# A change to a kernel

A Trainium2 kernel in raw Bass. Each change is traced through the code before it is run; then its result is given, and at the end why.

## The inputs

From the reference program:

~~~python
D_MODEL = 2048
BATCH = 1
SEQ = 256
DEPTH = 1
HEAD_DIM = 128
N_ATTN_HEADS = 8
ATTN_WIDTH = N_ATTN_HEADS * HEAD_DIM
N_CONV_GROUPS = 8
CONV_CH = N_CONV_GROUPS * HEAD_DIM
MIX_WIDTH = ATTN_WIDTH + CONV_CH
IN_COLS = 3 * ATTN_WIDTH + 2 * CONV_CH
CONV_K = 31
MOBA_BLOCK = 256
MOBA_TOPK = 3
Q_CHUNK = 128
D_FF = -(-8 * D_MODEL // (3 * 256)) * 256
N_MOD = 6
RMS_EPS = 1e-6
LN_EPS = 1e-5
NEG_INF = -1e30
CHUNK = 64
N_META = 16
D_ATTN = D_MODEL // 2
ATTN_HEADS = D_ATTN // HEAD_DIM
POOL_WINDOWS = (2, 4, 8, 16)
N_POOL_GROUPS = len(POOL_WINDOWS)
D_POOL = D_MODEL // 2
POOL_GROUP_DIM = D_POOL // N_POOL_GROUPS
D_FF_2 = 11 * D_MODEL // 4
CONV_WIDTH = 3
Q_BLOCK = 128
EPS = 1e-6
SPLIT_SIZES = (D_ATTN, D_ATTN, D_ATTN, ATTN_HEADS, D_POOL, D_MODEL, D_MODEL)
SPLIT_IDX = tuple(int(i) for i in np.cumsum(SPLIT_SIZES)[:-1])
D_IN = sum(SPLIT_SIZES)
F_OFF = 3 * D_ATTN
_drawn_inputs = setup_inputs
def setup_inputs(seed=0):
    out = dict(first_inputs(seed))
    for name, value in second_inputs(seed + 1).items():
        if name != "x":
            out[name + "_2"] = value
    return out
def setup_inputs(seed=0):
    import zlib
    import numpy as np
    out = dict(_drawn_inputs(seed))
    spreads = {}
    factors = {'mix_pre_g': 7.378,
     'mix_post_g': 7.185,
     'conv_b': 4.908,
     'conv_ln_g': 7.377,
     'conv_ln_b': 8.0,
     'ffn_pre_g': 5.957,
     'ffn_post_g': 7.903,
     'mix_pre_g_2': 3.217,
     'mix_post_g_2': 11.642,
     'ffn_pre_g_2': 9.057,
     'ffn_conv_b_2': 21.383,
     'ffn_post_g_2': 65.15}
    for name, (base, spread) in spreads.items():
        noise = np.random.default_rng([zlib.crc32(name.encode()), seed]).standard_normal(out[name].shape)
        drawn = base * np.exp(spread * noise) if base else spread * noise
        out[name] = __import__('jax').numpy.asarray(drawn.astype(out[name].dtype))
    for name, factor in factors.items():
        out[name] = (out[name] * factor).astype(out[name].dtype)
    return out
~~~

## The kernel

This version passes the check below. Parts that the changes do not touch are left out, as marked.

~~~python
import concourse.bass as bass
from concourse import mybir
from contextlib import ExitStack, contextmanager
D = 2048
KT = D // 128
SEQ, META = 256, 16
ALL = SEQ + META
LIVE0 = META - 2
LIVE = ALL - LIVE0
HD, HEADS = 128, 8
DA = HD * HEADS
AT = DA // 128
CONV_K = 31
F = 5632
FT = F // 128
CHUNK = 512
NCHUNK = F // CHUNK
# ... lines 18 to 20 left out
RING = 4
# ... lines 22 to 27 left out
FFN_HALVES = NCHUNK * 24
HALVES = 112 + FFN_HALVES + 2 + 64 + 96 + 2 + 32 + FFN_HALVES
POOL_X = [kt % 3 != 2 and kt < KT - 1 for kt in range(KT)]
ADA_ROW = [(2, a) for a in range(KT)] + [(3 + r // 3, 3 * b + r % 3) for b in range(4) for r in range(6)] \
    + [(3 + r // 4, 12 + r % 4) for r in range(8)] + [(5, a) for a in range(KT)]
ADA_RING = 4
# ... lines 34 to 40 stand in the diff
        self.c, self.i, self.per, self.c0 = start, None, 0, 0
    def enter(self, i, per):
        self.i, self.per, self.c0 = i, per, self.c
    def leave(self, trips):
        assert self.c - self.c0 == self.per, (self.c - self.c0, self.per)
        self.c, self.i = self.c0 + self.per * trips, None
    def at(self, mult=1, add=0):
        base = self.c * mult + add
        return base if self.i is None or not self.per else self.i * (self.per * mult) + base
    def div(self, d, mult, add):
        base = (self.c // d) * mult + add
        if self.i is None or not self.per:
            return base
        assert self.per % d == 0
        return self.i * (self.per // d * mult) + base
    def mod(self, d):
        assert self.i is None or self.per % d == 0
        return self.c % d
    def next(self, n=1, mult=1, add=0):
        self.c += n
        return self.at(mult, add)
class Banks:
    def __init__(self):
        self.had, self.pair, self.read = [Count(), Count()], 0, None
# ... lines 65 to 69 left out
        b, self.read = self.bank(), self.had[self.pair].at(1, 2)
# ... lines 71 to 79 left out
def loop(eng, trips, *counts):
    flat = []
    for c, per in counts:
        if isinstance(c, Banks):
            flat += [(c.had[0], (per + 1) // 2), (c.had[1], per // 2)]
        else:
            flat.append((c, per))
    counts = flat
    with eng.Fori(0, trips) as i:
        for c, per in counts:
            c.enter(i, per)
        yield i
    for c, _ in counts:
        c.leave(trips)
def ds(start, size=1):
    return bass.ds(start, size)
def build(nc, x, c, ada_w, ada_b, mix_pre_g, mix_post_g, w_in, conv_w, conv_b, conv_ln_g, conv_ln_b,
# ... lines 97 to 102 left out
    with ctx:
        base = (nc.sbuf_base + 31) // 32 * 32
        sizes = dict(raw=RING * 4096, hi=RING * 4096, lo=RING * 4096, xt=KT * ALL * 4,
                     hhi=KT * ALL * 4, hlo=KT * ALL * 4, r1=KT * ALL * 4, r2=38400, r3=40960)
        at, region = 0, {}
# ... lines 108 to 120 left out
        def sem(name):
            return ctx.enter_context(nc.semaphore(name))
# ... lines 123 to 132 left out
        y1 = place("y1", "hhi", 0, [128, KT, ALL])
# ... lines 134 to 147 left out
        acc_b = place("acc_b", "r2", 27136, [128, D])
# ... lines 149 to 165 left out
        ada_raw = place("ada_raw", "r3", 0, [128, ADA_RING, D])
        acc = place("acc", "r3", ADA_RING * 8192, [128, D])
# ... lines 168 to 180 left out
        mask = sb("mask", [128, QSUM])
# ... lines 182 to 185 left out
        cact = sb("cact", [128, KT])
# ... lines 187 to 201 left out
        C_GP = C_GA + D
# ... lines 203 to 208 left out
        consts = sem("consts")
        tr_done = sem("tr_done")
        tr_copied = sem("tr_copied")
        cact_ready = sem("cact_ready")
# ... lines 213 to 222 stand in the diff
        coef_ready = sem("coef_ready")
        sq_ready = sem("sq_ready")
        sq_used = sem("sq_used")
# ... lines 226 to 231 left out
        h_ready = sem("h_ready")
# ... lines 233 to 235 left out
        y_zero = sem("y_zero")
# ... lines 237 to 241 left out
        s_done = sem("s_done")
        v_done = sem("v_done")
        soft = sem("soft")
# ... lines 245 to 268 left out
        def _(sp):
            halves = Count()
            def half(src):
                slot = halves.mod(RING)
                sp.wait_ge(lo_ready, halves.at(1, 1))
                sp.dma_start(raw[:, slot], src).then_inc(raw_loaded[slot], 16)
# ... lines 275 to 286 left out
            for part in (1, 0):
                with loop(sp, 4, (pre, 4)) as i:
                    rows = [sp.snap(i * 512 + n * 128) for n in range(4)]
                    for n in range(4):
                        slot = pre.mod(4)
# ... lines 292 to 309 left out
            def ffn(gate, up, up0, down):
                for n in range(2):
                    k_tiles(gate, 0, n * 256, D)
                for n in range(2):
                    k_tiles(up, 0, up0 + n * 256, D)
                with loop(sp, NCHUNK - 1, (halves, 24)) as i:
                    gates = [sp.snap(i * CHUNK + CHUNK + n * 256) for n in range(2)]
                    rows = sp.snap(i * CHUNK)
                    ups = [sp.snap(i * CHUNK + up0 + CHUNK + n * 256) for n in range(2)]
                    for col in gates:
                        k_tiles(gate, 0, col, D)
                    down_rows(down, rows)
                    for col in ups:
                        k_tiles(up, 0, col, D)
                down_rows(down, (NCHUNK - 1) * CHUNK)
# ... lines 325 to 327 left out
            for n in range(2):
                slot = halves.mod(RING)
                sp.wait_ge(lo_ready, halves.at(1, 1))
                sp.dma_start(raw[:, slot].rearrange("p t n -> p (t n)").rearrange("p (t n) -> p t n", n=128),
                             w_in_2[1024 * n:1024 * n + 1024, C_F:C_F + 128].rearrange("(t p) n -> p t n", p=128))\
                  .then_inc(raw_loaded[slot], 16)
# ... lines 334 to 365 left out
        def _(gp):
            gp.memset(ident[:, :], 0.0).then_inc(consts, 1)
            gp.memset(ones[:, :], 1.0).then_inc(consts, 1)
            gp.memset(eps[:, 0:1], 1e-6).then_inc(consts, 1)
            gp.memset(eps[:, 1:2], 1e-5).then_inc(consts, 1)
            gp.wait_ge(consts, 4)
            gp.affine_select(out=ident[:, :], in_=ident[:, :], compare_op=ALU.not_equal, fill=1.0,
                             base=0, pattern=[[-1, 128]], channel_multiplier=1).then_inc(consts, 1)
            gp.memset(mask[:, :], 0.0).then_inc(consts, 1)
            gp.wait_ge(consts, 6)
            m = mask[:, 0:512].rearrange("p (j k) -> p j k", j=2)
            gp.affine_select(out=m, in_=m, compare_op=ALU.is_ge, fill=NEG, base=0,
                             pattern=[[128, 2], [-1, SEQ]], channel_multiplier=1).then_inc(consts, 1)
            def ada_load(a):
                slot, (part, kt) = ADA_SLOT[a], ADA_ROW[a]
# ... lines 381 to 387 stand in the diff
                for kt in range(KT):
                    if POOL_X[kt]:
                        gp.wait_ge(y_scaled, n * KT + kt + 1)
                        gp.tensor_tensor(xt[:, kt, cols], xt[:, kt, cols], src[:, kt, cols], ALU.add).then_inc(x_added, 1)
            def sum_squares(before, width):
                for kt in range(KT):
                    gp.wait_ge(sq_ready, before + kt + 1)
                    if kt == 0:
                        gp.tensor_copy(rstd[:, 0:width], sq[:, 0, 0:width]).then_inc(sq_used, 1)
                    else:
                        gp.wait_ge(sq_used, before + kt)
                        gp.tensor_tensor(rstd[:, 0:width], rstd[:, 0:width], sq[:, kt % 2, 0:width], ALU.add)\
                          .then_inc(sq_used, 1)
# ... lines 401 to 428 stand in the diff
            gp.memset(mask[:, :], 0.0).then_inc(consts, 1)
            gp.memset(u2[:, :, 0:META], 0.0).then_inc(pads, 1)
            gp.memset(lf[0][:, 0:256], 0.0).then_inc(pads, 1)
            gp.memset(lf[1][:, 0:256], 0.0).then_inc(pads, 1)
            gp.wait_ge(consts, 8)
            for j in range(3):
                m = mask[0:QT, QO[j]:QO[j] + QW[j]]
                gp.affine_select(out=m, in_=m, compare_op=ALU.is_ge, fill=NEG, base=LIVE0 + QT * j,
                                 pattern=[[-1, QW[j]]], channel_multiplier=1).then_inc(consts, 1)
            gp.tensor_scalar(pick[:, :], ident[0:HEADS, 0:HEADS], -1.0 / SCALE, 0.0, ALU.mult, ALU.add)\
              .then_inc(consts, 1)
            gp.wait_ge(consts, 12)
            with loop(gp, 4) as i:
                gp.wait_ge(s_done, i * 2 + HEADS)
                for o in range(2):
                    gp.tensor_copy(sel[:, o, :], pick[:, ds(i * 2 + o)].to_broadcast([HEADS, QT]))\
# ... lines 445 to 447 left out
            gp.wait_ge(h_ready, 4 * KT)
            gp.memset(y[:, :, SB], 0.0).then_inc(y_zero, 1)
# ... lines 450 to 452 left out
        def _(act):
            halves, done, banks = Count(), Count(RING), Banks()
            def convert():
                if halves.i is None and halves.c >= HALVES:
                    return
                slot = halves.mod(RING)
                act.wait_ge(raw_loaded[slot], halves.div(RING, 16, 16))
                act.wait_ge(half_used, halves.at(1, 1))
                act.activation(w_hi[:, slot], raw[:, slot], ACT.Copy).then_inc(hi_ready, 1)
# ... lines 462 to 487 left out
            def copied(out_ap, in_ap):
                act.wait_ge(tr_done, seen.next())
                act.activation(out_ap, in_ap, ACT.Copy).then_inc(tr_copied, 1)
# ... lines 491 to 494 left out
            act.activation(cact[:, :], ccol, ACT.Silu).then_inc(cact_ready, 1)
# ... lines 496 to 505 left out
            def square(src, cols, kt):
                if sqs.c >= 2:
                    act.wait_ge(sq_used, sqs.at(1, -1))
# ... lines 509 to 518 left out
            def squares_of_sums(src, cols, first, n_halves):
                for o in range(2):
                    act.wait_ge(bank_free[first + o], banks.read)
                    square(src, cols, n_halves + o)
            def root(width, n=D, summed=None):
                if summed is None:
                    act.wait_ge(sq_used, sqs.at())
                else:
                    act.wait_ge(sum_ready, summed)
                act.activation(stat[:, 0:width], bank[:, B_N, 0:width], ACT.Sqrt, scale=1.0 / n,
                               bias=eps[:, 0:1] if n == D else eps[:, 1:2]).then_inc(root_ready, 1)
            def h_tile(kt, cols, shift=None):
                act.wait_ge(term_ready, terms.next())
                if shift is None:
                    act.activation(h_hi[:, kt, cols], y[:, kt, cols], ACT.Copy).then_inc(h_hi_ready, 1)
# ... lines 534 to 539 left out
            cens = Count()
            squares(xt, SB)
            act.wait_ge(consts, 5)
            root(SEQ)
            act.wait_ge(mod_ready, 2)
            for kt in range(KT):
# ... lines 546 to 562 stand in the diff
                        for o in range(2):
                            act.wait_ge(bank_free[2 + o], banks.free())
                            act.activation(sigg[:, o], bank[:, b + o, 0:SEQ], ACT.Sigmoid).then_inc(bank_free[b + o], 1)
                done.next(4)
                banks.close()
            vs, masked, pts, outs = Count(), Count(), Count(), Count()
            def exps(sm, tiles, v_parts):
                act.wait_ge(v_done, vs.next())
                for dst, src in v_parts:
                    act.activation(dst, src, ACT.Copy).then_inc(v_copied, 1)
                act.wait_ge(p_masked, masked.next())
                for rows, o, w, j in tiles:
                    act.activation(sm[0:rows, o:o + w], sm[0:rows, o:o + w], ACT.Exp, bias=mx[0:rows, j:j + 1],
                                   accum_out=rs[0:rows, j:j + 1]).then_inc(p_exp, 1)
            def copy_pt(parts):
                act.wait_ge(pt_done, pts.next())
                for dst, src in parts:
                    act.activation(dst, src, ACT.Copy).then_inc(pt_copied, 1)
            def round_out(a_hi, head, width):
                act.wait_ge(o_done, outs.next())
                act.activation(a_hi[:, ds(head), 0:width], bank[:, B_P:B_P + 1, 0:width], ACT.Copy).then_inc(o_hi, 1)
            def attend(n, pair, sm, exp_tiles, v_parts, pt_parts, a_hi, width):
                if n == 4:
                    copy_pt(pt_parts)
                if n == 5:
                    round_out(a_hi, pair * 2, width)
                    act.wait_ge(v_done, vs.at(1, 1))
                if n in (2, 6):
                    exps(sm, exp_tiles, v_parts)
                if n == 8:
                    copy_pt(pt_parts)
                if n == 9:
                    round_out(a_hi, pair * 2 + 1, width)
# ... lines 596 to 602 stand in the diff
                    if pair is not None:
                        attend1(n, pair)
                    if n in (5, 8, 11):
                        act.wait_ge(half_used, done.next(4))
                        b = banks.close()
# ... lines 608 to 620 stand in the diff
                    attend1(n, 3)
                if n == 8:
                    attend1(9, 3)
                if 1 <= n <= 8:
                    act.wait_ge(half_used, done.next(1))
                    b = banks.close()
# ... lines 627 to 635 stand in the diff
                    root(SEQ, DA)
                    for t in range(AT):
                        act.wait_ge(ln_term, t + 1)
                        act.activation(cv[:, t, :], cv[:, t, :], ACT.Silu, bias=lnb[:, t:t + 1]).then_inc(ln_silu, 1)
                        act.wait_ge(ln_silu, t + 1)
                        act.activation(c_hi[:, t, SB], cv[:, t, :], ACT.Copy).then_inc(mix_hi, 1)
            done.next(8)
            for _ in range(8):
                banks.close()
            for j in range(8):
                convert()
                convert()
                if j:
                    squares_of_sums(y1, SB, b, 2 * j - 2)
# ... lines 650 to 657 left out
            taps, gelus, hids = Count(), Count(), Count()
            def gate1(i, b, t):
                for o in range(2):
                    act.activation(sg[:, t + o], bank[:, b + o, 0:SEQ], ACT.Silu).then_inc(bank_free[b + o], 1)
            def up1(i, b, t):
                for o in range(2):
                    act.wait_ge(bank_free[b + o], banks.read)
                    act.activation(hid_hi[:, t + o], hid[:, t + o], ACT.Copy).then_inc(hid_hi_ready, 1)
            def tap(dst, i, b, t, first):
                for o in range(2):
                    ch = i * 4 + (t + o + first)
                    act.activation(dst[:, t + o:t + o + 1, :], bank[:, b + o:b + o + 1, 0:SEQ], ACT.Identity,
                                   scale=pcol[:, 4, ds(ch)], bias=pcol[:, 3, ds(ch)]).then_inc(tap_ready, 1)
            def gate2(i, b, t):
                tap(sg, i, b, t, 0)
                for o in range(2):
                    act.wait_ge(bank_free[b + o], banks.read)
                    act.activation(sg[:, t + o], sg[:, t + o], ACT.Gelu_apprx_tanh).then_inc(gelu_ready, 1)
            def up2(i, b, t):
                tap(va, i, b, t, FT)
# ... lines 678 to 700 stand in the diff
                    if j:
                        squares_of_sums(y, SB, b, 2 * j - 2)
                    done.next(1)
# ... lines 704 to 710 stand in the diff
            def forget_gates(step):
                if step == 0:
                    act.wait_ge(half_used, done.next(2))
                    act.wait_ge(mod_ready, 6)
# ... lines 715 to 720 left out
                if step == 2:
                    act.activation(sc_in[:, :], sc_in[:, :], ACT.Exp, scale=-1.0).then_inc(f_step, 1)
                if step == 3:
                    act.activation(sc_in[:, :], sc_in[:, :], ACT.Ln, bias=1.0).then_inc(f_step, 1)
            every = slice(0, ALL)
            attend2 = lambda n, pair: attend(
# ... lines 727 to 756 left out
            def gate(dst, bias, tile):
                b = banks.close()
                for o in range(2):
                    act.activation(dst[:, o:o + 1], bank[:, b + o:b + o + 1, 0:LIVE], ACT.Sigmoid,
                                   bias=bias[:, ds(tile + o)]).then_inc(bank_free[b + o], 1)
            for n in range(10):
# ... lines 763 to 767 left out
                if 1 <= n <= 8:
                    act.wait_ge(d_ready, n)
                    act.activation(d_hi[:, n - 1], sq[:, (n - 1) % 2, 0:LIVE], ACT.Copy).then_inc(d_hi_ready, 1)
# ... lines 771 to 775 left out
            for g in range(4):
# ... lines 777 to 780 left out
                for o in range(2):
                    t = 2 * g + o
                    act.wait_ge(d_lo_ready if t < 2 else pl_lo_ready, AT if t < 2 else t - 1)
                    act.activation(sq[:, t % 2, 0:LIVE], bank[:, b + o, 0:LIVE], ACT.Copy, scale=pscale[:, t:t + 1])\
                       .then_inc(bank_free[b + o], 1)
                    act.wait_ge(bank_free[b + o], banks.read)
                    act.activation(pl_hi[:, t], sq[:, t % 2, 0:LIVE], ACT.Copy).then_inc(pl_hi_ready, 1)
            def mix(body):
                skip(2, 1)
                for o in range(2):
                    act.wait_ge(m_ready, ms.next())
                    act.activation(m_hi[:, ds(body * 2 + o)], gp_s[:, o:o + 1], ACT.Copy).then_inc(m_hi_ready, 1)
            with loop(act, 7, (halves, 12), (done, 12), (banks, 4), (ms, 2)) as i:
                mix(i)
                for n in range(2):
# ... lines 796 to 798 left out
                    if n == 1:
                        act.wait_ge(m_lo_ready, ms.at())
# ... lines 801 to 810 left out
            for b in range(4):
                act.wait_ge(bank_free[b], banks.had[b // 2].at(1, 1))
# ... lines 813 to 825 left out
            out_tiles(b, 14)
            squares_of_sums(y2, ST, b, 14)
            root(LIVE, summed=3)
# ... lines 829 to 835 stand in the diff
                   .then_inc(last_copied, 1)
        @block.vector
        def _(dve):
            halves, done, banks = Count(), Count(RING), Banks()
            def convert():
                if halves.i is None and halves.c >= HALVES:
                    return
                slot = halves.mod(RING)
                dve.wait_ge(hi_ready, halves.at(1, 1))
                dve.tensor_tensor(w_lo[:, slot], raw[:, slot], fp(w_hi[:, slot]), ALU.subtract).then_inc(lo_ready, 1)
                halves.next()
            def group(n=4):
                for _ in range(n):
# ... lines 849 to 865 left out
            def clear(dst):
                dve.memset(dst[:, :], 0.0).then_inc(acc_zero, 1)
                dve.wait_ge(acc_zero, zeros.next())
            def finish(part):
                dve.wait_ge(ada_sum, parts_done.next())
                dve.tensor_tensor(mod[:, part], bank[:, B_N, 496:512], adab[:, KT * part:KT * part + KT], ALU.add)\
                   .then_inc(mod_ready, 1)
            def mod_rows(dst, i):
                for n in range(4):
                    dve.wait_ge(pre_loaded[n], pre.div(4, 16, 16))
                    dve.wait_ge(pre_used, pre.at(1, 4))
                    dve.scalar_tensor_tensor(out=dst[:, :], in0=ada_pre[:, n], scalar=cact[:, ds(i * 4 + n)],
                                             in1=dst[:, :], op0=ALU.mult, op1=ALU.add).then_inc(pre_used, 1)
                    pre.next()
            def shift_term(kt):
                dve.scalar_tensor_tensor(out=y[:, ds(kt), SB], in0=xt[:, ds(kt), SB], scalar=coef[:, 0, ds(kt)],
                                         in1=rstd[:, 0:SEQ].rearrange("p (a n) -> p a n", a=1),
                                         op0=ALU.mult, op1=ALU.mult).then_inc(term_ready, 1)
            roots, hs, ys = (Count() for _ in range(3))
            def inverse(width):
                dve.wait_ge(root_ready, roots.at(1, 1))
# ... lines 887 to 892 left out
            def h_rest(kt, cols, shift=None):
                dve.wait_ge(h_hi_ready, hs.next())
                if shift is None:
                    dve.tensor_tensor(h_lo[:, kt, cols], y[:, kt, cols], fp(h_hi[:, kt, cols]), ALU.subtract)\
                       .then_inc(h_ready, 1)
# ... lines 898 to 908 left out
            def residual(src, cols, scale):
                width = cols.stop - cols.start
                def add(kt):
                    if POOL_X[kt]:
                        return
                    dve.wait_ge(y_scaled, ys.at(1, kt + 1))
                    dve.tensor_tensor(xt[:, kt, cols], xt[:, kt, cols], src[:, kt, cols], ALU.add).then_inc(x_ready, 1)
                for kt in range(KT):
                    dve.scalar_tensor_tensor(out=src[:, kt, cols], in0=src[:, kt, cols], scalar=scale[:, kt:kt + 1],
                                             in1=rstd[:, 0:width], op0=ALU.mult, op1=ALU.mult).then_inc(y_scaled, 1)
                    if kt:
                        add(kt - 1)
                add(KT - 1)
                ys.next(KT)
                n = ys.c // KT
                dve.wait_ge(x_ready, n * (KT - sum(POOL_X)))
                dve.wait_ge(x_added, n * sum(POOL_X))
            dve.wait_ge(cact_ready, 1)
# ... lines 927 to 934 left out
            dve.scalar_tensor_tensor(out=coef[:, 0], in0=mod[:, 1], scalar=1.0, in1=g_mix1,
                                     op0=ALU.add, op1=ALU.mult).then_inc(coef_ready, 1)
# ... lines 937 to 950 left out
            dve.wait_ge(h_ready, KT)
            dve.memset(upad[:, :, 0:CONV_K - 1], 0.0).then_inc(conv_step, 1)
            steps = Count(1)
            def conv(t, first, last):
                def u(j):
                    return upad[:, ds(t), j:j + SEQ]
                w = lambda j: cwt[:, ds(t), j]
                dst = (cv[:, ds(t), :], cvb[:, :].rearrange("p (a n) -> p a n", a=1))
                for j in range(first, last):
                    if j in (0, 1, CONV_K):
                        dve.wait_ge(conv_step, steps.at())
                    else:
                        dve.wait_ge(conv_step, steps.at(1, -1))
                    if j == 0:
                        op = dve.tensor_scalar(dst[0], u(0), w(0), cb[:, ds(t)], ALU.mult, ALU.add)
                    elif j == 1:
                        op = dve.tensor_scalar(dst[1], u(1), w(1), None, ALU.mult)
                    elif j < CONV_K:
                        op = dve.scalar_tensor_tensor(out=dst[j % 2], in0=u(j), scalar=w(j), in1=dst[j % 2],
                                                      op0=ALU.mult, op1=ALU.add)
                    else:
# ... lines 972 to 988 stand in the diff
                a = banks.close()
                for o in range(2):
# ... lines 991 to 1012 stand in the diff
            def softmax_max(sm, parts, tiles, rows):
                dve.wait_ge(s_done, scored.next())
                for o, w, src in parts:
                    dve.scalar_tensor_tensor(out=sm[0:rows, o:o + w], in0=src, scalar=SCALE, in1=mask[0:rows, o:o + w],
                                             op0=ALU.mult, op1=ALU.add).then_inc(soft, 1)
                dve.wait_ge(soft, soft_n.next(len(parts)))
                for o, w, j in tiles:
                    dve.reduce_max(mx[0:rows, j:j + 1], sm[0:rows, o:o + w], AX.X).then_inc(soft, 1)
                dve.wait_ge(soft, soft_n.next(len(tiles)))
                n = len(tiles)
                dve.tensor_scalar(mx[0:rows, 0:n], mx[0:rows, 0:n], -1.0, None, ALU.mult).then_inc(p_masked, 1)
            def softmax_norm(sm, tiles, rows):
                n = len(tiles)
                dve.wait_ge(p_exp, exped.next(n))
                dve.reciprocal(rs[0:rows, 0:n], rs[0:rows, 0:n]).then_inc(soft, 1)
                dve.wait_ge(soft, soft_n.next())
                for o, w, j in tiles:
                    dve.tensor_scalar(sm[0:rows, o:o + w], sm[0:rows, o:o + w], rs[0:rows, j:j + 1], None, ALU.mult)\
                       .then_inc(p_ready, 1)
            def out_rest(a_hi, a_lo, head, width):
                dve.wait_ge(o_hi, outs.next())
                dve.tensor_tensor(a_lo[:, ds(head), 0:width], bank[:, B_P:B_P + 1, 0:width],
                                  fp(a_hi[:, ds(head), 0:width]), ALU.subtract).then_inc(o_lo, 1)
            def attend(n, pair, sm, parts, tiles, rows, a_hi, a_lo, width):
                if n in (5, 9):
                    out_rest(a_hi, a_lo, pair * 2 + n // 9, width)
                if n in (1, 5):
                    softmax_max(sm, parts, tiles, rows)
                if n in (3, 7):
# ... lines 1042 to 1048 stand in the diff
                    if pair is not None:
# ... lines 1050 to 1067 stand in the diff
                    dve.tensor_tensor(dst[:, first + o, SB], dst[:, first + o, SB], bank[:, b + o, 0:SEQ], ALU.add)\
                       .then_inc(bank_free[b + o], 1)
            for n in range(16):
                convert()
                if n <= 8:
                    attend1(n, 3)
                if n == 8:
                    attend1(9, 3)
                if n < 8:
# ... lines 1077 to 1083 stand in the diff
                    done.next(8)
                    for _ in range(8):
                        banks.close()
                if n >= 9:
                    dve.wait_ge(half_used, done.next())
                    add_group(y1, 2 * (n - 9))
                if n == 9:
                    dve.wait_ge(mu_sum, 1)
                    dve.tensor_scalar(stat[:, 0:SEQ], bank[:, B_N, 0:SEQ], 1.0 / DA, None, ALU.mult).then_inc(stat_ready, 1)
                    dve.wait_ge(stat_ready, 1)
                    for t in range(AT):
                        dve.tensor_tensor(cv[:, t, :], cv[:, t, :], stat[:, 0:SEQ], ALU.subtract).then_inc(cen_ready, 1)
                if n == 11:
                    inverse(SEQ)
                    for t in range(AT):
                        dve.scalar_tensor_tensor(out=cv[:, t, :], in0=cv[:, t, :], scalar=lng[:, t:t + 1],
                                                 in1=rstd[:, 0:SEQ], op0=ALU.mult, op1=ALU.mult).then_inc(ln_term, 1)
# ... lines 1101 to 1114 left out
            dve.tensor_tensor(coef[:, 1], mod[:, 2], g_mixp1, ALU.mult).then_inc(coef_ready, 1)
            dve.scalar_tensor_tensor(out=coef[:, 2], in0=mod[:, 4], scalar=1.0, in1=g_ffn1,
                                     op0=ALU.add, op1=ALU.mult).then_inc(coef_ready, 1)
# ... lines 1118 to 1122 left out
            hids, taps, nexts, gelus = (Count() for _ in range(4))
            def rest(t):
                for o in range(2):
                    dve.wait_ge(hid_hi_ready, hids.next())
                    dve.tensor_tensor(hid_lo[:, t + o], hid[:, t + o], fp(hid_hi[:, t + o]), ALU.subtract)\
                       .then_inc(hid_lo_ready, 1)
            def down(with_ada, with_mod=False):
                dve.wait_ge(y_zero, 1 if with_ada else 2)
                for j in range(8):
                    if with_mod and j == 2:
                        finish(5)
                        dve.wait_ge(mod_ready, 6)
                        dve.tensor_tensor(coef[:, 3], mod[:, 5], g_ffnp1, ALU.mult).then_inc(coef_ready, 1)
# ... lines 1136 to 1139 left out
            def gate1(i, t):
                skip(4, 1)
            def up1(i, t):
# ... lines 1143 to 1149 left out
            def more_taps(dst, i, b, t, first):
                for k in (1, 2):
                    for o in range(2):
                        if k == 1:
                            dve.wait_ge(tap_ready, taps.next())
                        else:
                            dve.wait_ge(tap_next, nexts.at(1, o + 1))
                        ch = i * 4 + (t + o + first)
                        dve.scalar_tensor_tensor(out=dst[:, t + o:t + o + 1, :], in0=bank[:, b + o:b + o + 1, k:k + SEQ],
                                                 scalar=pcol[:, 4 + k, ds(ch)], in1=dst[:, t + o:t + o + 1, :],
                                                 op0=ALU.mult, op1=ALU.add)\
                           .then_inc(tap_next if k == 1 else bank_free[b + o], 1)
                nexts.next(2)
            def gate2(i, t):
                more_taps(sg, i, group(), t, 0)
            def up2(i, t):
                b = group()
                more_taps(va, i, b, t, FT)
                for o in range(2):
                    dve.wait_ge(bank_free[b + o], banks.read)
                    dve.wait_ge(gelu_ready, gelus.next())
                    dve.tensor_tensor(hid[:, t + o], va[:, t + o], sg[:, t + o], ALU.mult).then_inc(hid_ready, 1)
                rest(t)
            def ffn(gate, up, n_taps, with_ada):
# ... lines 1174 to 1185 stand in the diff
            inverse(SEQ)
            residual(y, SB, coef[:, 3])
            inverse(ALL)
            h_tiles(slice(0, ALL), g_mix2)
# ... lines 1190 to 1194 left out
            for n in range(9):
                dve.wait_ge(scan, n + 1)
                a, b, s = lf[n % 2], lf[(n + 1) % 2], 1 << n
                dve.tensor_tensor(b[:, 256:], a[:, 256:], a[:, 256 - s:256 + ALL - s], ALU.add).then_inc(scan, 1)
# ... lines 1199 to 1207 left out
            dve.wait_ge(consts, 11)
# ... lines 1209 to 1315 left out
        def _(pe):
            halves, banks = Count(), Banks()
            def half(x_hi, x_lo, kts, width, first, last, fixed=None):
                slot = halves.mod(RING)
# ... lines 1320 to 1346 left out
            def turn(pairs):
# ... lines 1348 to 1350 left out
                for dst, src in pairs:
                    rows = src.shape[0]
# ... lines 1353 to 1379 left out
            def ada_total(acc):
# ... lines 1381 to 1383 left out
                mm.then_inc(ada_sum, 1)
# ... lines 1385 to 1405 left out
            def turn_p(n_tiles, parts):
                pe.wait_ge(p_ready, probs_n.next(n_tiles))
                for dst, src in parts:
                    rows = src.shape[0]
# ... lines 1410 to 1435 left out
            def heads1(attended):
                banks.pair = 0
                v_ready = banks.had[0].at(1, 1)
                for n in range(12):
                    if attended:
# ... lines 1441 to 1447 stand in the diff
            with loop(pe, 3, (halves, 12), (banks, 3), (probs_n, 4), (ptc, 2), (vtc, 2)):
                heads1(True)
            v_ready = banks.had[0].at(1, 1)
            for n in range(16):
                if n <= 8:
# ... lines 1453 to 1459 stand in the diff
                    pe.wait_ge(conv_step, 1 + AT * (CONV_K + 1))
                    pe.wait_ge(mod_ready, 3)
                    for t in range(AT):
                        mm = pe.matmul(bank[:, B_N, 0:SEQ], ones[:, :], cv[:, t, :], start=t == 0, stop=t == AT - 1)
# ... lines 1464 to 1466 left out
                if n == 10:
                    channel_sums(SEQ, AT)
                if n == 0:
                    pe.wait_ge(o_lo, HEADS // 2)
# ... lines 1471 to 1477 stand in the diff
                for q in range(2):
                    quarter(q, c_hi, c_lo, SB, AT, ready=(mix_ready, 0))
            pe.wait_ge(mod_ready, 5)
            squares_summed(SEQ)
            channel_sums(SEQ)
            downs = Count()
            def ffn(cols, h_base, with_ada):
                def chunk(ready=None):
                    for g in range(2):
                        product(h_hi, h_lo, cols, ready=ready)
                def down():
                    pe.wait_ge(hid_lo_ready, downs.next(4))
                    for j in range(8):
                        half(lambda kt: hid_hi[:, kt], lambda kt: hid_lo[:, kt], range(4), SEQ, True, True)
                chunk((h_ready, h_base))
                chunk()
                with loop(pe, NCHUNK - 1, (halves, 24), (banks, 12), (downs, 4)):
                    chunk()
                    down()
                    chunk()
                pe.wait_ge(hid_lo_ready, downs.next(4))
                for j in range(8):
                    half(lambda kt: hid_hi[:, kt], lambda kt: hid_lo[:, kt], range(4), SEQ, True, True)
                    if j == 0 and with_ada:
                        pe.wait_ge(ada_used, 64)
                        ada_total(acc)
                pe.wait_ge(mod_ready, 6)
                squares_summed(SEQ)
# ... lines 1506 to 1551 left out
            for h in range(2):
                slot = halves.mod(RING)
# ... lines 1554 to 1616 left out
~~~

## The check

Each version is built for the chip and then run in the instruction-level simulator with its race detector on. The run must end, and the outputs must be finite and agree with the reference within bounds. A version can fail by a data race, a semaphore race, a deadlock, NaN or inf, wrong values, a read of memory that it has not written, or a refusal by the build. The simulator fills memory that was never written with NaN and refuses most reads of bytes that still belong to an earlier tile.

## Change 1, to the kernel above

~~~diff
--- before.py
+++ after.py
@@ -34,7 +34,6 @@
 ADA_SLOT = [a % 4 for a in range(KT)] + [r % 3 for r in range(24)] + [r % 4 for r in range(8)] \
     + [a % 4 if a < KT - (NCHUNK - 1) else 0 for a in range(KT)]
 ADA_TAIL = (0, 1, 3, 4, 6, 7, 9, 10)
-DVE_COL = 1664
 SB, ST = slice(META, ALL), slice(LIVE0, ALL)
 class Count:
     def __init__(self, start=0):
@@ -213,10 +212,7 @@
         pre_loaded = [sem(f"pre_loaded{n}") for n in range(4)]
         pre_used = sem("pre_used")
         ada_loaded = [sem(f"ada_loaded{n}") for n in range(ADA_RING)]
-        ada_scaled = sem("ada_scaled")
         ada_used = sem("ada_used")
-        ada_rest = sem("ada_rest")
-        rest_zero = sem("rest_zero")
         acc_zero = sem("acc_zero")
         ada_sum = sem("ada_sum")
         mod_ready = sem("mod_ready")
@@ -381,7 +377,6 @@
                 before = [b for b in range(a) if ADA_SLOT[b] == slot]
                 if before:
                     gp.wait_ge(ada_used, before[-1] + 1)
-                    gp.wait_ge(ada_rest, min(before[-1] + 1, 3 * KT))
                 gp.dma_start(ada_raw[:, slot], ada_w[128 * kt:128 * kt + 128, part * D:(part + 1) * D])\
                   .then_inc(ada_loaded[slot], 16)
             def residual(src, cols, n):
@@ -401,28 +396,14 @@
             gp.wait_ge(ada_sum, 2)
             for a in range(ADA_RING):
                 ada_load(a)
-            for a in range(4 * KT):
-                part, kt = ADA_ROW[a]
-                cols = slice(0, DVE_COL if part < 5 else D)
-                dst = acc_b if part == 3 else acc
-                if kt == 0:
-                    if part == 4:
-                        gp.wait_ge(ada_sum, 3)
-                    if part == 5:
-                        sum_squares(KT + AT, SEQ)
-                        residual(y1, SB, 0)
-                        gp.wait_ge(h_ready, 2 * KT)
-                        gp.memset(y[:, :, SB], 0.0).then_inc(y_zero, 1)
-                        gp.wait_ge(ada_sum, 5)
-                    gp.memset(dst[:, cols], 0.0).then_inc(acc_zero, 1)
-                    gp.wait_ge(acc_zero, part + 1)
-                gp.wait_ge(ada_scaled, a + 1)
-                if a:
-                    gp.wait_ge(ada_used, a)
-                gp.tensor_tensor(dst[:, cols], dst[:, cols], ada_raw[:, ADA_SLOT[a], cols], ALU.add).then_inc(ada_used, 1)
-                for b in range(ADA_RING, 4 * KT):
-                    if a == max(x for x in range(b) if ADA_SLOT[x] == ADA_SLOT[b]):
-                        ada_load(b)
+            for a in range(ADA_RING, 3 * KT + 4):
+                ada_load(a)
+            sum_squares(KT + AT, SEQ)
+            residual(y1, SB, 0)
+            gp.wait_ge(h_ready, 2 * KT)
+            gp.memset(y[:, :, SB], 0.0).then_inc(y_zero, 1)
+            for a in range(3 * KT + 4, 4 * KT):
+                ada_load(a)
             sum_squares(3 * KT + AT, SEQ)
             residual(y, SB, 1)
             gp.wait_ge(h_ready, 3 * KT)
@@ -546,17 +527,9 @@
                 h_tile(kt, SB, mod[:, 0])
                 if kt % 4 == 3 and kt < 4 * LEAD:
                     convert()
-            slot_loads = [Count() for _ in range(ADA_RING)]
-            act.wait_ge(cact_ready, 1)
-            def ada_row(kt, slot):
-                act.wait_ge(ada_loaded[slot], slot_loads[slot].next(1, 16))
-                act.activation(ada_raw[:, slot], ada_raw[:, slot], ACT.Copy, scale=cact[:, ds(kt)])\
-                   .then_inc(ada_scaled, 1)
-            with loop(act, 4, (halves, 8), (done, 8), (banks, 2), *((c, 1) for c in slot_loads)) as i:
+            with loop(act, 4, (halves, 8), (done, 8), (banks, 2)):
                 for n in range(8):
                     convert()
-                    if n % 2:
-                        ada_row(i * 4 + n // 2, n // 2)
                     if n == 4:
                         act.wait_ge(half_used, done.next(4))
                         b = banks.close()
@@ -596,7 +569,7 @@
             attend1 = lambda n, pair: attend(n, pair, sm1, [(128, 0, SEQ, 0), (128, SEQ, SEQ, 1)],
                                              [(v_t1[:, :, :], quarters(B_V, 2))],
                                              [(p_t1[:, :], bank[:, B_P, 0:384])], a1_hi, SEQ)
-            def heads1(body, pair):
+            def heads1(pair):
                 banks.pair = 0
                 for n in range(12):
                     convert()
@@ -608,13 +581,9 @@
                         for o in range(2):
                             act.activation(qkv1[:, n // 4 + n // 11 - 1, o], bank[:, b + o, 0:SEQ], ACT.Copy)\
                                .then_inc(bank_free[b + o], 1)
-                    if n % 2 == 0:
-                        k = n // 2
-                        ada_row(body * 3 + k if k < 3 else (body + 1) * 3 + (k - 6), k % 3)
-            heads1(0, None)
-            with loop(act, 3, (halves, 12), (done, 12), (banks, 3), (vs, 2), (masked, 2), (pts, 2), (outs, 2),
-                      *((c, 2) for c in slot_loads[:3])) as i:
-                heads1(i + 1, i)
+            heads1(None)
+            with loop(act, 3, (halves, 12), (done, 12), (banks, 3), (vs, 2), (masked, 2), (pts, 2), (outs, 2)) as i:
+                heads1(i)
             for n in range(16):
                 convert()
                 if n <= 8:
@@ -627,9 +596,6 @@
                     for o in range(2):
                         act.activation(y1[:, 2 * n - 2 + o, SB], bank[:, b + o, 0:SEQ], ACT.Copy)\
                            .then_inc(bank_free[b + o], 1)
-                if n in ADA_TAIL:
-                    k = ADA_TAIL.index(n)
-                    ada_row(12 + k % 4, k % 4)
                 if n == 9:
                     squares(cv, slice(0, SEQ), AT, (cen_ready, cens))
                 if n == 11:
@@ -678,23 +644,16 @@
                 for o in range(2):
                     act.wait_ge(hid_ready, hids.next())
                     act.activation(hid_hi[:, t + o], hid[:, t + o], ACT.Copy).then_inc(hid_hi_ready, 1)
-            def ffn(gate, up, n_hids, with_ada, n_sum):
+            def ffn(gate, up, n_hids, n_sum):
                 def chunk(i, read):
                     for g in range(2):
                         read(i, group(), 2 * g)
                 first = (gate, 0), (gate, 2), (up, 0), (up, 2)
-                a = 0
                 for read, t in first:
                     read(0, group(), t)
-                    for n in range(with_ada * (2 - t // 2)):
-                        ada_row(a, ADA_SLOT[3 * KT + a])
-                        a += 1
-                with loop(act, NCHUNK - 1, (halves, 24), (done, 24), (banks, 12), (hids, n_hids),
-                          (slot_loads[0], with_ada)) as i:
+                with loop(act, NCHUNK - 1, (halves, 24), (done, 24), (banks, 12), (hids, n_hids)) as i:
                     chunk(i + 1, gate)
                     skip(8, 8)
-                    if with_ada:
-                        ada_row(i + a, 0)
                     chunk(i + 1, up)
                 for j in range(8):
                     convert()
@@ -704,7 +663,7 @@
                     b = banks.close()
                 squares_of_sums(y, SB, b, 14)
                 root(SEQ, summed=n_sum)
-            ffn(gate1, up1, 0, 1, 2)
+            ffn(gate1, up1, 0, 2)
             squares(xt, slice(0, ALL), update=1)
             root(ALL)
             h_tiles(slice(0, ALL))
@@ -829,7 +788,7 @@
             squares(xt, ST, update=2)
             root(LIVE)
             h_tiles(ST)
-            ffn(gate2, up2, 4, 0, 4)
+            ffn(gate2, up2, 4, 4)
             for n in range(8):
                 act.wait_ge(last_done, n + 1)
                 act.activation(outrow[:, n % 2, 512 * (n // 2):512 * (n // 2) + 512], bank[:, B_S + n % 4, :], ACT.Copy)\
@@ -972,17 +931,27 @@
                         op = dve.tensor_tensor(dst[0], dst[0], dst[1], ALU.add)
                     op.then_inc(conv_step, 1)
                     steps.next()
+            rows, slot_loads = Count(), [Count() for _ in range(ADA_RING)]
+            def ada_row(dst, slot, kt, first=False):
+                dve.wait_ge(ada_loaded[slot], slot_loads[slot].next(1, 16))
+                if first:
+                    op = dve.tensor_scalar(dst[:, :], ada_raw[:, slot], cact[:, kt:kt + 1], None, ALU.mult)
+                else:
+                    dve.wait_ge(ada_used, rows.at())
+                    op = dve.scalar_tensor_tensor(out=dst[:, :], in0=ada_raw[:, slot], scalar=cact[:, ds(kt)],
+                                                  in1=dst[:, :], op0=ALU.mult, op1=ALU.add)
+                op.then_inc(ada_used, 1)
+                rows.next()
             def gated(body, tile):
                 if tile is not None:
                     for o in range(2):
                         dve.wait_ge(bank_free[2 + o], banks.had[1].at(1, 1))
                 for n in range(8):
                     convert()
-                    if n in (2, 4, 6):
-                        rest_row(acc, n // 2 - 1)
+                    if n % 2:
+                        ada_row(acc, n // 2, body * 4 + n // 2, tile is None and n == 1)
                     if tile is not None:
                         conv(tile, 4 * n, 4 * n + 4)
-                rest_row(acc, 3)
                 dve.wait_ge(half_used, done.next(8))
                 g = banks.close()
                 g_read = banks.read
@@ -991,22 +960,10 @@
                     dve.wait_ge(bank_free[g + o], g_read)
                     dve.tensor_tensor(upad[:, ds(body * 2 + o), CONV_K - 1:], bank[:, a + o:a + o + 1, 0:SEQ],
                                       sigg[:, o:o + 1], ALU.mult).then_inc(bank_free[a + o], 1)
-            rests, rest_zeros = Count(), Count()
-            def clear_rest(dst):
-                dve.memset(dst[:, DVE_COL:], 0.0).then_inc(rest_zero, 1)
-                dve.wait_ge(rest_zero, rest_zeros.next())
-            def rest_row(dst, slot):
-                dve.wait_ge(ada_scaled, rests.at(1, 1))
-                if rests.c:
-                    dve.wait_ge(ada_rest, rests.at())
-                dve.tensor_tensor(dst[:, DVE_COL:], dst[:, DVE_COL:], ada_raw[:, slot, DVE_COL:], ALU.add)\
-                   .then_inc(ada_rest, 1)
-                rests.next()
-            clear_rest(acc)
             gated(0, None)
-            with loop(dve, 3, (halves, 8), (done, 8), (banks, 2), (steps, CONV_K + 1), (rests, 4)) as i:
+            with loop(dve, 3, (halves, 8), (done, 8), (banks, 2), (steps, CONV_K + 1), (rows, 4),
+                      *((c, 1) for c in slot_loads)) as i:
                 gated(i + 1, i)
-            clear_rest(acc_b)
             for o in range(2):
                 dve.wait_ge(bank_free[2 + o], banks.had[1].at(1, 1))
             scored, soft_n, exped, outs = (Count() for _ in range(4))
@@ -1042,7 +999,7 @@
                     softmax_norm(sm, tiles, rows)
             attend1 = lambda n, pair: attend(n, pair, sm1, [(0, 512, bank[:, B_S, :])], [(0, SEQ, 0), (SEQ, SEQ, 1)],
                                              128, a1_hi, a1_lo, SEQ)
-            def heads1(pair, tile):
+            def heads1(body, pair, tile):
                 banks.pair = 0
                 for n in range(12):
                     convert()
@@ -1050,18 +1007,17 @@
                         attend1(n, pair)
                     if n == 6 and pair is None:
                         finish(2)
-                        clear_rest(acc)
                     if n % 2:
                         k = n // 2
-                        rest_row(acc if k >= 3 else acc_b, k % 3)
+                        ada_row(acc if k >= 3 else acc_b, k % 3, body * 3 + k % 3, pair is None and k % 3 == 0)
                     conv(tile, min(3 * n, 2 * n + 8), min(3 * n + 3, 2 * n + 10))
                 done.next(12)
                 for _ in range(3):
                     banks.close()
-            heads1(None, 3)
+            heads1(0, None, 3)
             with loop(dve, 3, (halves, 12), (done, 12), (banks, 3), (steps, CONV_K + 1), (scored, 2), (soft_n, 8),
-                      (exped, 4), (outs, 2), (rests, 6)) as i:
-                heads1(i, i + 4)
+                      (exped, 4), (outs, 2), (rows, 6), *((c, 2) for c in slot_loads[:3])) as i:
+                heads1(i + 1, i, i + 4)
             def add_group(dst, first):
                 b = banks.close()
                 for o in range(2):
@@ -1077,7 +1033,7 @@
                     conv(AT - 1, 4 * n, 4 * n + 4)
                 if n - 1 in ADA_TAIL:
                     k = ADA_TAIL.index(n - 1)
-                    rest_row(acc if k >= 4 else acc_b, k % 4)
+                    ada_row(acc if k >= 4 else acc_b, k % 4, 12 + k % 4)
                 if n == 14:
                     finish(3)
                 if n == 8:
@@ -1174,12 +1130,18 @@
                 def chunk(i, read):
                     for g in range(2):
                         read(i, 2 * g)
-                chunk(0, gate)
-                chunk(0, up)
+                a = 0
+                for read, t in (gate, 0), (gate, 2), (up, 0), (up, 2):
+                    read(0, t)
+                    for n in range(with_ada * (2 - t // 2)):
+                        ada_row(acc, ADA_SLOT[3 * KT + a], a, a == 0)
+                        a += 1
                 with loop(dve, NCHUNK - 1, (halves, 24), (done, 24), (banks, 12), (hids, 4), (taps, 2 * n_taps),
-                          (nexts, 2 * n_taps), (gelus, n_taps)) as i:
+                          (nexts, 2 * n_taps), (gelus, n_taps), (rows, with_ada), (slot_loads[0], with_ada)) as i:
                     chunk(i + 1, gate)
                     down(with_ada)
+                    if with_ada:
+                        ada_row(acc, 0, i + a)
                     chunk(i + 1, up)
                 down(with_ada, bool(with_ada))
             ffn(gate1, up1, 0, 1)
@@ -1441,7 +1403,6 @@
                         attend1(n, v_ready)
                     elif n == 5:
                         pe.wait_ge(ada_used, 16)
-                        pe.wait_ge(ada_rest, 16)
                         ada_total(acc)
                     quarter(n % 4, h_hi, h_lo, SB)
             heads1(False)
@@ -1453,7 +1414,6 @@
                     attend1(n, v_ready)
                 if n == 13:
                     pe.wait_ge(ada_used, 44)
-                    pe.wait_ge(ada_rest, 44)
                     pe.wait_ge(ln_term, 1)
                     ada_total(acc_b)
                 if n == 8:
@@ -1471,7 +1431,6 @@
                 half(lambda kt: a1_hi[:, kt, :], lambda kt: a1_lo[:, kt, :],
                      range(n // 8 * 4, n // 8 * 4 + 4), SEQ, True, True)
             pe.wait_ge(ada_used, 48)
-            pe.wait_ge(ada_rest, 48)
             pe.wait_ge(mod_ready, 4)
             ada_total(acc)
             for j in range(8):
~~~

### Trace

1. The hunks, in order.
- Top: `DVE_COL` is deleted.
- Semaphores: `ada_scaled`, `ada_rest` and `rest_zero` are deleted.
- Pool `ada_load`: the `ada_rest` wait is dropped.
- Pool main: the memset and add loop over 64 rows becomes loads 4..51, then `sum_squares`, `residual`, the `y` memset, then loads 52..63.
- ACT, several hunks: `ada_row`, `slot_loads` and a `cact_ready` wait go; `heads1` and `ffn` lose parameters, and both `ffn` calls are changed.
- DVE: a new `ada_row` touches `ada_raw`, `cact`, `acc`, `acc_b`, `ada_loaded` and `ada_used`. It is called from `gated`, `heads1`, the tail and `ffn`. `rest_row` and `clear_rest` go.
- PE: three `ada_rest` waits go.

2. Does the row sequence on DVE match `ADA_ROW` and `ADA_SLOT`?
- `gated(0, None)` calls at n=1,3,5,7 with slots 0..3 and kt 0..3; bodies 1..3 give kt 4..15. These are rows 0..15, slot a%4.
- `heads1` body b: k=0..2 goes to `acc_b` (part 3), slots 0..2, kt 3b..3b+2; k=3..5 goes to `acc` (part 4), same slots and kt. That is `(3 + r // 3, 3 * b + r % 3)` with slot r%3: rows 16..39.
- Tail: n=1,2,4,5 gives `acc_b`, kt 12..15; n=7,8,10,11 gives `acc`, kt 12..15. Rows 40..47, slots 0..3 twice.
- `ffn`: `2 - t // 2` gives 2,1,2,1, so a=0..5 in slots 0,1,2,3,0,1; the loop then does `i + a` = 6..15 in slot 0, as `ADA_SLOT` has for a>=6. Rows 48..63.
The order agrees throughout.

3. Do the counters in the loops agree? `rows` is 4 before the `gated` loop, and with per 4 it leaves at 16. In trip 1, its first row waits `ada_used >= 1*4+4 = 8`, which is its row number. First `heads1` reaches 22; three trips of 6 give 40; the tail gives 48; six ffn rows give 54; ten trips give 64. `slot_loads`: each is 1, then 4; slots 0..2 go to 6, then 12, while slot 3 stays 4. The tail makes 14,14,14,6. The ffn prologue makes 16,16,15,7 and the loop takes slot 0 to 26. In ffn trip 0 the wait is 17*16 and in trip 9 it is 26*16. The Pool loads of slot 0 are 4+8+2+12 = 26. With `with_ada` 0, per is 0 and `leave` asserts 0 == 0. Closed.

4. Can a load overwrite a slot before its row is read, or wait for ever? `gp.wait_ge(ada_used, before[-1] + 1)` names the row that last used the slot. Load 4 waits 1, load 16 waits 13, load 19 waits 17, load 40 waits 38, load 43 waits 16, load 48 waits 45, load 51 waits 48, load 52 waits 49, load 54 waits 53, load 63 waits 63. Each wait is for rows below the loaded row, and loads are issued in row order. Row a therefore waits only on loads up to a, which wait only on rows below a. One DMA at a time is in flight per slot semaphore, so a full multiple of 16 means that its data landed, as the Trainium skill's DMA page requires.

5. Does Pool's move of `sum_squares(KT + AT, SEQ)` after load 51 create a cycle? Load 51 needs `ada_used` 48, reached at DVE n=11 of the tail. The old Pool also reached that block only after adding row 47. The rows through n=11 do not need this later sum: `n == 11` uses `inverse(SEQ)` after ACT's `root(SEQ, DA)`, whose `cv` squares are summed by `channel_sums(SEQ, AT)` on PE. DVE rows 48..51 are already loaded. Row 52 needs load 52, behind `residual(y1, SB, 0)`, `h_ready >= 2 * KT` and the `y` memset. Those need DVE's residual and h tiles, issued before `ffn`. No edge runs back to row 52. `down` then waits `y_zero` 1, which is incremented ahead of load 52. No cycle.

6. Are the accumulators free when a `first` row overwrites them without an `ada_used` wait?
- Row 0, `acc`: PE's totals of parts 1 and 0 may read it. `finish` waits `ada_sum` on DVE; the lines calling it for those parts are left out, but `coef[:, 0]` reads `mod[:, 1]` before this, and Pool's load 0 follows `gp.wait_ge(ada_sum, 2)`. Row 0 waits `ada_loaded[0]`, so both totals are past.
- Row 16, `acc_b`: any earlier read there is past for the same reason.
- Row 19, `acc`: PE reads part 2 at its n=5 after `ada_used` 16. DVE runs `finish(2)` at n=6 and row 19 at n=7. `finish` waits `dve.wait_ge(ada_sum, parts_done.next())`, value 3.
- Row 48, `acc`: PE reads part 4 after `ada_used` 48. The line that calls `finish(4)` is left out; `coef[:, 2]` reads `mod[:, 4]` before `ffn`, and `finish(5)` counts on the earlier calls through `parts_done`. In addition, load 48 alone would not order it; that finish does. The printed PE line `pe.wait_ge(mod_ready, 5)` also shows that part 4 is finished before PE can start the ffn products, which DVE's first `read` waits for.

7. Are same-engine dependencies ordered? The Trainium skill's Vector page warns that the DRAIN does not make a read after a write safe. Each non-first row has `dve.wait_ge(ada_used, rows.at())`: row 1 waits 1, row 17 waits 17, row 20 waits 20, row 49 waits 49. The previous writer of either accumulator is therefore complete. `first` rows use `tensor_scalar`, which reads no accumulator, so removing the memsets leaves no unwritten byte: all D columns are written.

8. Can different increments meet one wait on `ada_used`? Pool's `.then_inc(ada_used, 1)` is gone with its loop, so only DVE increments it. Rows 16, 19 and 48 have no `ada_used` wait for the preceding row. The PSUM page states that the VectorE queue is strict FIFO; besides, rows 15 and 16 are separated by the gated output and the convolution waits. `conv` relies on the same kind of in-order count with `steps.at(1, -1)`. No second engine can fill it.

9. Do the PE totals read finished sums? `ada_used` 16 is rows 0..15 of `acc`. 44 is rows through 43, the last of part 3; 48 is the last of part 4; 64 the last of part 5. Rows now cover whole columns, so no `ada_rest` partner is needed. DVE reaches row 43 at tail n=5 while PE waits at n=13, and `finish(3)` is at DVE n=14. For part 5, `ada_total(acc)` comes after j=0 and DVE's `finish(5)` at j=2, with all 64 rows issued before that final `down`. No inversion.

10. Are the operands legal? `ada_raw[:, slot]` and `dst[:, :]` are [128, 2048] fp32 in SBUF, and the scalar is a [128,1] column of `cact`. The form equals `mod_rows`. In `first` rows kt is the integer 0 (body 0, or a=0), so the slice `kt:kt + 1` is static. `cact` comes from ACT's Silu, and DVE waits `cact_ready` 1 early. The value is raw*cact + acc in fp32, the same sum as before.

11. ACT leftovers: `heads1(None)`, `heads1(i)`, `ffn(gate1, up1, 0, 2)` and `ffn(gate2, up2, 4, 4)` match their new signatures. The loop without `as i` uses no `i` in its visible lines. On DVE, `rows` is also a parameter of `softmax_max`, but parameters shadow only locally. Whether a left-out line rebinds `rows` before the second `ffn` is not shown.

12. Weighing: no printed line yields a fault. The riskiest new access is the unguarded overwrite of `acc` at row 19, closed by `finish(2)` one step earlier through `ada_sum`; the one at row 48 has a left-out finish before it. The forecast is a pass, with small doubt over left-out lines.

Verdict before the run: it passes the check (chance of passing: 88 in 100).

### Result

The version failed with a data race.

~~~text
RaceCondition: Single-core race (core 0)
READ(mask) without proper synchronization with prior op WRITE(mask) which is Pool instruction #12, but this READ is only synchronized with Pool instructions through #11.
Prior Instruction I-1334 :  PL TensorScalarAffineSelect out=[dt.float32@mask_set:[[656, 128], [1, 512]]] in=[R[Pool_val_-246811958_1335], dt.float32@mask_set:[[656, 128], [1, 512]]] base=0 pattern=[[128, 2], [-1, 256]] channel_multiplier=1 compare_op=AluOpType.is_ge fill_value=nan  update:S[consts]++1
Current Instruction I-5192 : DVE TensorScalarPtr wait:S[s_done]>=R[DVE_tmp_5189] out=[dt.float32@sm1_71_set:[[512, 128], [1, 512]]] in=[dt.float32@bank_set+2048:[[4096, 128], [1, 512]], 0.08838834764831845, dt.float32@mask_set:[[656, 128], [1, 512]]] op0=AluOpType.mult reverse0=False op1=AluOpType.add reverse1=False apply_transpose=False is_tensor_scalar_addr=False is_scalar_tensor_tensor=True is_tensor_tensor_scan=False negate_second_output=False  update:S[soft]++1
~~~

## Trying a fix

DVE's `scalar_tensor_tensor` in `softmax_max` reads `mask`; Pool #12, the first causal `affine_select`, wrote it. DVE is ordered only through Pool #11. Four memsets, the `ident` select and the `mask` memset take `consts` to 6; #12 makes it 7, and no printed wait in layer one asks for 7. Previously Pool's later adds raised `ada_used`; PE waited for 16 of them before scores, so `s_done` also ordered #12. The change deleted Pool's `gp.tensor_tensor(...)` with `.then_inc(ada_used, 1)`; DVE now raises that count. A DMA issued by Pool does not show that #12 finished. DVE needs a wait for 7 before its first `softmax_max`. One wait before `heads1(0, None, 3)` covers all these reads; the second mask already has `dve.wait_ge(consts, 11)`.

~~~diff
--- before.py
+++ after.py
@@ -1015,4 +1015,5 @@
                 for _ in range(3):
                     banks.close()
+            dve.wait_ge(consts, 7)
             heads1(0, None, 3)
             with loop(dve, 3, (halves, 12), (done, 12), (banks, 3), (steps, CONV_K + 1), (scored, 2), (soft_n, 8),
~~~

Pool waits for 6 before #12, so 7 means that the causal mask is complete. Pool reaches 7 without needing DVE's heads, so no cycle forms. Increment 8 comes after `h_ready` has passed 3 * KT, hence after this wait, and cannot race with it. No counter or space total changes. The doubt left is another Pool or ACT ordering that rode on `ada_used` or `ada_scaled` in a left-out line; the printed readers have other waits. Chance of passing: 82 in 100.

The patched version passed the check.

The run confirms that `dve.wait_ge(consts, 7)` closes the race and that nothing hidden behind it fails the check; the patched version was not run on a chip. The patch cures the fault: the seventh increment is the select itself. The change stays whole. `heads1(0, None, 3)` has no `softmax_max`, so the wait could also stand just after it. The printed code shows no other place to mend.

## Why change 1 failed

A read needs a wait or an explicit drain that covers the writer's completion; the code and the message decide this. Before the change DVE had that cover even earlier, in `finish(2)`, through PE's `ada_sum`.

On a chip, much work separates the two accesses, so actual stale data is unclear (not run).

The trace in hindsight. No step visited `mask`. Step 8 noted "Pool's `.then_inc(ada_used, 1)` is gone with its loop, so only DVE increments it", and treated this only as relief from a semaphore race. It did not ask what else depended on the Pool origin of that signal. Step 9 likewise checked the PE totals for finished sums, not for what their `ada_sum` had carried to DVE.

The printed code would have shown it: `softmax_max` reads `mask[0:rows, o:o + w]`, and the printed DVE wait `dve.wait_ge(consts, 11)` comes far later. Step 12's "no printed line yields a fault" was therefore false, and the risk it named, the overwrite of `acc` at row 19, was not the fault.

The row, slot and load counts of steps 2 to 4 recount correctly.

To carry over. When work and its semaphore increments move from one engine to another, list what the old engine had read and written earlier, and check that each later access which relied on the old increments to come after those reads and writes, even through a third engine, still has a completion wait that covers them.
